# A change to a kernel

A Trainium2 kernel in raw Bass for eight cores. Each change is traced through the code before it is run; then its result is given, and at the end why.

## The reference

~~~python
import jax, jax.numpy as jnp
from jax import lax
import numpy as np
D_MODEL = 1024
BATCH = 2
SEQ = 8192
DEPTH = 1
CHUNK = 64
N_LEFT_CHUNKS = 8
BAND = (N_LEFT_CHUNKS + 1) * CHUNK
MIX_WIDTH = D_MODEL
CONV_WIDTH = MIX_WIDTH // 2
ATTN_WIDTH = MIX_WIDTH - CONV_WIDTH
HEAD_DIM = 64
N_HEADS = ATTN_WIDTH // HEAD_DIM
CONV_KERNEL = 31
MAX_REL = 128
D_FF = 2816
FFN_CONV_KERNEL = 3
IN_COLS = 2 * CONV_WIDTH + 3 * ATTN_WIDTH
EPS = 1e-6
NEG_INF = -1e30
kernel_name = "chunk_causal_conformer_hybrid_block"
def rms_norm(x, g):
    xf = x.astype(jnp.float32)
    y = xf * lax.rsqrt(jnp.mean(xf * xf, axis=-1, keepdims=True) + EPS)
    return (y * g.astype(jnp.float32)).astype(x.dtype)
def layer_norm(x, g, b):
    xf = x.astype(jnp.float32)
    mu = jnp.mean(xf, axis=-1, keepdims=True)
    xc = xf - mu
    var = jnp.mean(xc * xc, axis=-1, keepdims=True)
    y = xc * lax.rsqrt(var + EPS) * g.astype(jnp.float32) + b.astype(jnp.float32)
    return y.astype(x.dtype)
def causal_depthwise_conv(x, w, b):
    k = w.shape[0]
    c = x.shape[-1]
    y = lax.conv_general_dilated(
        x, w[:, None, :].astype(x.dtype), window_strides=(1,), padding=[(k - 1, 0)],
        dimension_numbers=("NWC", "WIO", "NWC"), feature_group_count=c)
    return y + b.astype(x.dtype)
def conformer_conv_group(a_val, a_gate, dw_w, dw_b, ln_g, ln_b):
    h = a_val * jax.nn.sigmoid(a_gate)
    h = causal_depthwise_conv(h, dw_w, dw_b)
    h = layer_norm(h, ln_g, ln_b)
    return jax.nn.silu(h)
def rel_bias_band(rel_table):
    i = np.arange(CHUNK)[:, None]
    j = np.arange(BAND)[None, :]
    rel = N_LEFT_CHUNKS * CHUNK + i - j
    idx = np.clip(rel, -MAX_REL, MAX_REL) + MAX_REL
    return rel_table[:, idx]
def chunked_band_attention(q, k, v, rel_table):
    b, t, _ = q.shape
    nc = t // CHUNK
    pad = N_LEFT_CHUNKS * CHUNK
    q = q.reshape(b, nc, CHUNK, N_HEADS, HEAD_DIM)
    def band(z):
        z = z.reshape(b, t, N_HEADS, HEAD_DIM)
        z = jnp.pad(z, ((0, 0), (pad, 0), (0, 0), (0, 0)))
        zc = z.reshape(b, nc + N_LEFT_CHUNKS, CHUNK, N_HEADS, HEAD_DIM)
        return jnp.concatenate([zc[:, s:s + nc] for s in range(N_LEFT_CHUNKS + 1)], axis=2)
    kb = band(k)
    vb = band(v)
    scale = HEAD_DIM ** -0.5
    scores = jnp.einsum("bnqhd,bnkhd->bhnqk", q, kb,
                        preferred_element_type=jnp.float32) * scale
    scores = scores + rel_bias_band(rel_table).astype(jnp.float32)[None, :, None]
    key_pos = (jnp.arange(nc)[:, None] - N_LEFT_CHUNKS) * CHUNK + jnp.arange(BAND)[None, :]
    valid = (key_pos >= 0)[None, None, :, None, :]
    scores = jnp.where(valid, scores, NEG_INF)
    p = jax.nn.softmax(scores, axis=-1)
    out = jnp.einsum("bhnqk,bnkhd->bnqhd", p.astype(vb.dtype), vb)
    return out.reshape(b, t, ATTN_WIDTH)
def conv_gated_ffn(u, w_up, dw_w, dw_b, w_down):
    h = u @ w_up
    h = causal_depthwise_conv(h, dw_w, dw_b)
    gate, val = jnp.split(h, 2, axis=-1)
    return (jax.nn.gelu(gate) * val) @ w_down
def setup_inputs(seed: int = 0) -> dict:
    key = jax.random.key(seed)
    ks = jax.random.split(key, 20)
    L = DEPTH
    nrm = jax.random.normal
    f32 = jnp.float32
    return {
        "x": nrm(ks[0], (BATCH, SEQ, D_MODEL), f32),
        "norm_mix_pre": 1.0 + 0.05 * nrm(ks[1], (L, D_MODEL), f32),
        "w_in": nrm(ks[2], (L, D_MODEL, IN_COLS), f32) * D_MODEL ** -0.5,
        "conv_dw_w": nrm(ks[3], (L, CONV_KERNEL, CONV_WIDTH), f32) * CONV_KERNEL ** -0.5,
        "conv_dw_b": 0.01 * nrm(ks[4], (L, CONV_WIDTH), f32),
        "conv_ln_g": 1.0 + 0.05 * nrm(ks[5], (L, CONV_WIDTH), f32),
        "conv_ln_b": 0.01 * nrm(ks[6], (L, CONV_WIDTH), f32),
        "rel_bias": 0.5 * nrm(ks[7], (L, N_HEADS, 2 * MAX_REL + 1), f32),
        "w_out": nrm(ks[8], (L, MIX_WIDTH, D_MODEL), f32) * MIX_WIDTH ** -0.5,
        "norm_mix_post": 1.0 + 0.05 * nrm(ks[9], (L, D_MODEL), f32),
        "norm_ffn_pre": 1.0 + 0.05 * nrm(ks[10], (L, D_MODEL), f32),
        "w_up": nrm(ks[11], (L, D_MODEL, 2 * D_FF), f32) * D_MODEL ** -0.5,
        "ffn_dw_w": nrm(ks[12], (L, FFN_CONV_KERNEL, 2 * D_FF), f32) * FFN_CONV_KERNEL ** -0.5,
        "ffn_dw_b": 0.01 * nrm(ks[13], (L, 2 * D_FF), f32),
        "w_down": nrm(ks[14], (L, D_FF, D_MODEL), f32) * D_FF ** -0.5,
        "norm_ffn_post": 1.0 + 0.05 * nrm(ks[15], (L, D_MODEL), f32),
    }
def reference(x, norm_mix_pre, w_in, conv_dw_w, conv_dw_b, conv_ln_g, conv_ln_b,
              rel_bias, w_out, norm_mix_post, norm_ffn_pre, w_up, ffn_dw_w, ffn_dw_b,
              w_down, norm_ffn_post):
    h = x
    for l in range(DEPTH):
        u = rms_norm(h, norm_mix_pre[l])
        proj = u @ w_in[l]
        a_val, a_gate, q, k, v = jnp.split(
            proj, np.cumsum([CONV_WIDTH, CONV_WIDTH, ATTN_WIDTH, ATTN_WIDTH]).tolist(), axis=-1)
        conv_out = conformer_conv_group(a_val, a_gate, conv_dw_w[l], conv_dw_b[l],
                                        conv_ln_g[l], conv_ln_b[l])
        attn_out = chunked_band_attention(q, k, v, rel_bias[l])
        mixed = jnp.concatenate([conv_out, attn_out], axis=-1) @ w_out[l]
        h = h + rms_norm(mixed, norm_mix_post[l])
        u = rms_norm(h, norm_ffn_pre[l])
        f = conv_gated_ffn(u, w_up[l], ffn_dw_w[l], ffn_dw_b[l], w_down[l])
        h = h + rms_norm(f, norm_ffn_post[l])
    return h
~~~

## The kernel

This version passes the check below. Parts that the changes do not touch are left out, as marked.

~~~python
import numpy as np
from contextlib import ExitStack
import concourse.bass as bass
import concourse.mybir as mybir
from concourse.bass_utils import run_bass_kernel_spmd
F32 = mybir.dt.float32
BF16 = mybir.dt.bfloat16
AF = mybir.ActivationFunctionType
ALU = mybir.AluOpType
D = 1024
NT = 21
NQ = 17
QC = NQ * 128
OWN = 2048
DFF = 2816
EPS = 1e-6
NB = 53200
GR = 128
FINE, FINE_END = 9216, 12288
NH = 260
NO = 257
class Sched:
    def __init__(self, nc, es):
# ... lines 24 to 27 left out
        self.sem = {e: es.enter_context(nc.semaphore("s_" + e)) for e in self.eng}
# ... lines 29 to 51 left out
        def walk(o, d):
            span = sum(s * (n - 1) for s, n in d) + esz
            full = esz
            for s, n in d:
                full *= n
            if not d or full * 2 >= span or span <= 2 * GR:
                runs.append((o, o + span))
                return
            s, n = d[0]
            for i in range(n):
                walk(o + i * s, d[1:])
# ... lines 63 to 74 left out
    def _need(self, e, tok, out):
        if tok is None:
            return
        sem, name, val, peng = tok
        if peng == "pe" and e == "pe":
            return
        if self.known[e].get(name, 0) >= val:
            return
        cur = out.get(name)
        if cur is None or cur[2] < val:
            out[name] = tok
    def _emit_waits(self, e, need):
        kn = self.known[e]
        for name, tok in need.items():
            if kn.get(name, 0) >= tok[2]:
                continue
            self.eng[e].wait_ge(tok[0], tok[2])
            kn[name] = tok[2]
            for n, v in self.snap.get((name, tok[2]), {}).items():
                if kn.get(n, 0) < v:
                    kn[n] = v
# ... lines 96 to 110 left out
    def _record(self, tok, rc, wc):
        for c in rc:
            r = self.rd.get(c)
            if r is None:
                r = self.rd[c] = {}
            cur = r.get(tok[1])
            if cur is None or cur[2] < tok[2]:
                r[tok[1]] = tok
        for c in wc:
            self.wr[c] = tok
            self.rd[c] = {}
    def _cl(self, aps):
        out = []
        for a in aps:
            out += self.cells(a)
        return out
    def op(self, e, fn, reads=(), writes=()):
        rc, wc = self._cl(reads), self._cl(writes)
        self._deps(e, rc, wc)
        ins = fn(self.eng[e])
        self.cnt[e] += 1
        ins.then_inc(self.sem[e], 1)
        tok = (self.sem[e], "s_" + e, self.cnt[e], e)
        self.snap[(tok[1], tok[2])] = dict(self.known[e])
        self._record(tok, rc, wc)
        self.ninst[e] += 1
    def mm(self, fn, reads=(), writes=(), last=True):
        e = "pe"
        rc, wc = self._cl(reads), self._cl(writes)
        self._deps(e, rc, wc)
        ins = fn(self.eng[e])
        self.ninst[e] += 1
        tok = (self.sem[e], "s_pe", self.cnt[e] + 1, e)
        if last:
            self.cnt[e] += 1
            ins.then_inc(self.sem[e], 1)
            self.snap[(tok[1], tok[2])] = dict(self.known[e])
        self._record(tok, rc, wc)
    def dma(self, q, slot, fn, reads=(), writes=()):
        if slot not in self.dsem:
            self.dsem[slot] = [self.es.enter_context(self.nc.semaphore("d_" + slot)), 0]
        rc, wc = self._cl(reads), self._cl(writes)
        self._deps(q, rc, wc, self.dlast.get(slot))
        ins = fn(self.eng[q])
        ds = self.dsem[slot]
        ins.then_inc(ds[0], 16)
        ds[1] += 16
        tok = (ds[0], "d_" + slot, ds[1], None)
        self.dlast[slot] = tok
        self.snap[(tok[1], tok[2])] = dict(self.known[q])
        self._record(tok, rc, wc)
def cat(*lists):
    out = []
    for l in lists:
        out += list(l)
    return out
def build_program():
    nc = bass.Bass("TRN2", target_bir_lowering=False)
    dr = lambda name, shape, dt=F32, kind="ExternalInput": nc.dram_tensor(name, shape, dt, kind=kind).ap()
# ... lines 170 to 184 left out
    h1s = nc.dram_tensor("h1s", [OWN, D], F32).ap()
    scr1 = nc.dram_tensor("scr1", [4, 128, 8, NH], BF16).ap()
    scr2 = nc.dram_tensor("scr2", [4, 8, 128, NO], F32).ap()
    with ExitStack() as es:
        S = Sched(nc, es)
        big = es.enter_context(nc.sbuf_tensor("big", [128, NB], F32))
        PS = es.enter_context(nc.psum_tensor("ps", [128, 8, 512], F32))
        def view(off, shape, dt):
            n = int(np.prod(shape))
            nb = n * (4 if dt == F32 else 2)
            assert off % 4 == 0 and nb % 4 == 0 and off + nb <= NB * 4, (off, nb)
            ap = big[:, off // 4:(off + nb) // 4]
            if dt != F32:
                ap = ap.bitcast(dt)
            if len(shape) == 2:
                ap = ap.rearrange("p (a b) -> p a b", a=shape[0])
            elif len(shape) == 3:
                ap = ap.rearrange("p (a b c) -> p a b c", a=shape[0], b=shape[1])
            return ap
# ... lines 204 to 206 left out
        gbA = view(1024, [1024], F32)
        gbB = view(5120, [1024], F32)
        cvt = view(9216, [40], F32)
        fdw = view(9600, [44, 4], F32)
# ... lines 211 to 215 left out
        def newstat():
            i = stat_i[0]
            stat_i[0] += 1
            assert stat_i[0] <= 448
            return stat[:, i:i + 1]
        E = view(12288, [8, 1024], BF16)
# ... lines 222 to 227 left out
        T = [view(64000 + i * 5120, [20, 16, 8], BF16) for i in range(4)]
# ... lines 229 to 235 left out
        zst = [view(108160 + i * 8320, [8 * NO], F32) for i in range(4)]
        mvr = [view(142080 + i * 1152, [NO], F32) for i in range(2)]
        cb_ring = [view(144384 + i * 1152, [2, NO], BF16) for i in range(3)]
        csq_ring = [view(147840 + i * 1152, [2, NO], BF16) for i in range(3)]
        cs2 = [view(o, [8 * NO], BF16) for o in (142080, 146304, 108160, 116480)]
        etmp = [view(o, [640], F32) for o in (101120, 103680, 60032)]
        uT = {2: view(124800, [8, 512], BF16), 1: view(132992, [8, 128], BF16), 0: view(135040, [8, 512], BF16)}
        for i in range(3):
            uT[3 + i] = view(176256 + i * 8192, [8, 512], BF16)
        W_qkv = view(151680, [8, 1536], BF16)
        wsh = view(200832, [160, 8], BF16)
        mexp = view(203392, [16, 8], BF16)
        W_glu = view(12288, [8, 1024], BF16)
        xring = [view((28672, 64000)[i // 4] + i % 4 * 4096, [1024], F32) for i in range(8)]
        ubr = [view(45056 + i * 2048, [1024], BF16) for i in range(4)]
        sigr = [view(53248 + i * 2048, [512], F32) for i in range(2)]
        junk1 = view(57344, [1024], BF16)
        wst = [view(o, [1024], F32) for o in (84480, 88576, 92672, 96768, 100864, 80384, 143232, 147328)]
        W_out = view(151680, [8, 1024], BF16)
        xt4 = [view(o, [1024], F32) for o in (172160, 176256, 168064)]
        h1r4 = [view(180352 + i * 4096, [1024], F32) for i in range(4)]
        ub4 = [view((196736, 198784, 202880)[i], [1024], BF16) for i in range(3)]
        junk4 = view(200832, [1024], BF16)
        u2T = view(12288, [8, 2052], BF16)
        W_down = view(45184, [22, 1024], BF16)
        act = view(90240, [22, 1024], BF16)
        NRING, PF = 8, 6
        wring = [view(135296 + i * 2048, [8, 128], BF16) for i in range(NRING)]
        tA = [view(151680 + i * 4224, [1026], F32) for i in range(3)]
        tB = view(176256, [1024], F32)
        xsb = [view(164352 + i * 4224, [1026], F32) for i in range(2)]
        h1f = [view(180352 + i * 4096, [1024], F32) for i in range(2)]
        ot = [view(188544 + i * 4096, [1024], F32) for i in range(2)]
        junkF = view(196736, [1024], BF16)
        edge = view(204928, [44, 2], F32)
        w_in_v = w_in_d.rearrange("(k p) c -> p k c", p=128)
        slot_of = lambda w: 12 if w == 0 else (w - 1) % 12
        psb = lambda b: PS[:, b, :]
        psb16 = lambda b: PS[:, b, :].bitcast(BF16)
        ring_i = [0]
        def nbank(n=6):
            i = ring_i[0] % n
            ring_i[0] += 1
            return i
        def rstd_from(ssq, out, n_feat, m=128):
            tmp = newstat()
            S.op("pool", lambda e: e.tensor_scalar(out=tmp[0:m, :], in0=ssq[0:m, :], scalar1=1.0 / n_feat, scalar2=EPS, op0=ALU.mult, op1=ALU.add),
                 [ssq], [tmp])
            S.op("pool", lambda e: e.tensor_tensor(out=out[0:m, :], in0=tmp[0:m, :], in1=nh1[0:m, :], op=ALU.pow), [tmp, nh1], [out])
        order = [5, 6, 7, 8, 9, 10, 11, 12, 4] + list(range(13, 21)) + [0, 1, 2, 3]
        pos = {w: i for i, w in enumerate(order)}
        grp_of = lambda w: 0 if w < 4 else (1 if w == 4 else 2 + (w - 5) // 4)
        g0_of = {0: 0, 1: 4, 2: 5, 3: 9, 4: 13, 5: 17}
        def x_dma(w, after=()):
            i = pos[w] % 8
            S.dma("sp", "xt%d" % i, lambda e: e.dma_start(out=xring[i], in_=xw[w * 128:(w + 1) * 128, :]), after, [xring[i]])
        def s1a(w):
            xt, ub = xring[pos[w] % 8], ubr[pos[w] % 4]
            ssq, r = newstat(), newstat()
            S.op("act", lambda e: e.activation(out=junk1, in_=xt, func=AF.Square, accum_out=ssq), [xt], [junk1, ssq])
            rstd_from(ssq, r, D)
            S.op("dve", lambda e: e.scalar_tensor_tensor(out=ub, in0=xt, scalar=r, in1=gbA, op0=ALU.mult, op1=ALU.mult),
                 [xt, r, gbA], [ub])
        def s1b(w):
            ub = ubr[pos[w] % 4]
            pt = psb16(6 + pos[w] % 2)
            for k in range(8):
                S.mm(lambda e, k=k: e.transpose(out=pt[:, k * 128:(k + 1) * 128], in_=ub[:, k * 128:(k + 1) * 128], identity=ident_b),
                     [ub[:, k * 128:(k + 1) * 128], ident_b], [pt], last=(k == 7))
        def s1c(w, eng="act"):
            pt = psb16(6 + pos[w] % 2)
            g = grp_of(w)
            j = w - g0_of[g]
            dst = uT[g][:, :, j * 128:(j + 1) * 128]
            if eng == "act":
                S.op("act", lambda e: e.copy(out=dst, in_=pt.rearrange("p (k t) -> p k t", k=8)), [pt], [dst])
            else:
                S.op("dve", lambda e: e.tensor_copy(out=dst, in_=pt.rearrange("p (k t) -> p k t", k=8)), [pt], [dst])
        S.op("pool", lambda e: e.memset(nh1, -0.5), [], [nh1])
        def wg_dma(k):
            S.dma("sp", "wg%d" % k, lambda e: e.dma_start(out=wst[k], in_=w_in_v[:, k, 0:1024]), [], [wst[k]])
        def wg_cast(k):
            S.op("dve", lambda e: e.tensor_copy(out=W_glu[:, k, :], in_=wst[k]), [wst[k]], [W_glu[:, k, :]])
        gcols = [((4 + c) * 128, c * 128) for c in range(4)]
        fbanks = list(range(6))
        def glu_first(ks, part):
            c0, N = ((0, 256), (256, 256), (0, 512))[part]
            for k in ks:
                for j in range(6):
                    col = gcols[j // 2][j % 2]
                    b = fbanks[j]
                    S.mm(lambda e, k=k, b=b, col=col: e.matmul(psb(b)[:, c0:c0 + N], lhsT=W_glu[:, k, col:col + 128], rhs=uT[2][:, k, c0:c0 + N],
                                                               start=(k == 0 and part == 0), stop=(k == 7), skip_group_check=True),
                         [W_glu[:, k, col:col + 128], uT[2][:, k, c0:c0 + N]], [psb(b)], last=(k == 7))
        g_row, ones = gbB[0:1, :], view(60032, [128], F32)[0:1, :]
        S.dma("act", "c_g0", lambda e: e.dma_start(out=g_row, in_=gvec_d[0:1, :]), [], [gbB])
        S.op("dve", lambda e: e.memset(ones, 1.0), [], [ones])
        for w in order[:4]:
# ... lines 334 to 341 left out
        for h_ in range(2):
            S.mm(lambda e, h_=h_: e.matmul(psb(4 + h_), lhsT=ones, rhs=g_row[:, h_ * 512:(h_ + 1) * 512], start=True, stop=True),
                 [ones, gbB], [psb(4 + h_)])
        S.op("dve", lambda e: e.tensor_copy(out=gbA.rearrange("p (a b) -> p a b", a=2), in_=PS[:, 4:6, :]), [PS[:, 4:6, :]], [gbA])
        S.op("dve", lambda e: e.tensor_copy(out=ident_b, in_=ident_f), [ident_f], [ident_b])
# ... lines 347 to 367 left out
        def adv_dma():
            if nxt[0] < len(order):
                x_dma(order[nxt[0]])
                nxt[0] += 1
        def adv_a():
            if nxt[1] < len(order):
                s1a(order[nxt[1]])
                nxt[1] += 1
        def hookfn(lim):
            def f():
                if nxt[2] < lim:
                    w = order[nxt[2]]
                    nxt[2] += 1
                    s1b(w)
                    s1c(w)
                    if lim > 8:
                        adv_a()
                        adv_dma()
                    if nxt[3] < 8:
                        k = nxt[3]
                        nxt[3] += 1
                        S.dma("pool", "wq%d" % k, lambda e: e.dma_start(out=W_qkv[:, k, :], in_=w_in_v[:, k, 1024:2560]), [], [W_qkv[:, k, :]])
            return f
        def glu(g, hook, first=False, only=None):
            lo = 96 if g == 1 else 0
            N = 32 if g == 1 else 512
# ... lines 394 to 396 left out
            def fin(c, bg, bv):
                sg = sigr[c % 2][:, :N]
                S.op("act", lambda e: e.activation(out=sg, in_=psb(bg)[:, :N], func=AF.Sigmoid), [psb(bg)], [sg])
                dst = hglu[:, c, :, n0:n0 + nn]
                S.op("dve", lambda e: e.tensor_tensor(out=dst, in0=psb(bv)[:, :N].rearrange("p (n s) -> p s n", s=8),
                                                      in1=sg.rearrange("p (n s) -> p s n", s=8), op=ALU.mult), [psb(bv), sg], [dst])
            def blk(col, b, ks):
                for k in ks:
                    S.mm(lambda e, k=k: e.matmul(psb(b)[:, :N], lhsT=W_glu[:, k, col:col + 128], rhs=rhs(k), start=(k == 0), stop=(k == 7)),
                         [W_glu[:, k, col:col + 128], rhs(k)], [psb(b)], last=(k == 7))
# ... lines 407 to 435 left out
        def build_T(cc):
            dst = T[cc % 4]
            S.op("dve", lambda e: e.tensor_tensor(out=dst, in0=wsh[:, cc * 20:(cc + 1) * 20, :].unsqueeze(2).to_broadcast([128, 20, 16, 8]),
                                                  in1=mexp.unsqueeze(1).to_broadcast([128, 20, 16, 8]), op=ALU.mult), [wsh, mexp], [dst])
# ... lines 440 to 463 left out
        def build_E(h):
            et = etmp[h % 3]
            S.op("act", lambda e: e.activation(out=E[:, h, 0:640], in_=et, func=AF.Exp), [et], [E[:, h, 0:640]])
            if h + 3 < 8:
                S.dma("pool", "eu%d" % (h % 3), lambda e: e.dma_start(out=et, in_=biasT_d[h + 3]), [], [et])
        def copy_E(h):
            S.op("dve", lambda e: e.tensor_copy(out=E[:, h, 640:1024], in_=E[:, h, 0:384]), [E[:, h, 0:384]], [E[:, h, 640:1024]])
# ... lines 471 to 478 left out
            def go():
                if eng == "act":
                    S.op("act", lambda e: e.copy(out=dst, in_=src), [src], [dst])
                else:
                    S.op("dve", lambda e: e.tensor_copy(out=dst, in_=src), [src], [dst])
# ... lines 484 to 487 left out
        def flush(age=0):
            while pend and pend[0][2] <= tick[0] - age:
                pend.pop(0)[1]()
        def proj(g, lo, N, col, bank):
            b = bank()
            for k in range(8):
                S.mm(lambda e, k=k: e.matmul(psb(b)[:, :N], lhsT=W_qkv[:, k, col:col + 128], rhs=uT[g][:, k, lo:lo + N], start=(k == 0), stop=(k == 7)),
                     [W_qkv[:, k, col:col + 128], uT[g][:, k, lo:lo + N]], [psb(b)], last=(k == 7))
            return b
        def qkv(g, bank, eng=None):
            nt = 1 if g == 1 else 4
            N = nt * 128
# ... lines 500 to 527 left out
        QL = 32
# ... lines 529 to 563 left out
        def halo_out():
            b = nbank()
            for c in range(4):
                S.mm(lambda e, c=c: e.transpose(out=psb16(b)[:, c * QL:(c + 1) * QL], in_=htok[0:QL, c * 128:(c + 1) * 128],
                                                identity=ident_b[0:QL, 0:QL]), [htok, ident_b], [psb(b)], last=(c == 3))
            dst = attn_h
            S.op("dve", lambda e: e.tensor_copy(out=dst, in_=psb16(b)[:, 0:4 * QL].rearrange("p (c t) -> p c t", c=4)), [psb(b)], [dst])
# ... lines 571 to 586 left out
        def conv_stats(u):
            for j in range(2):
                blk = 2 * u + j
                for bank, src in ((6, cb_ring[u % 3]), (7, csq_ring[u % 3])):
                    S.mm(lambda e, bank=bank, src=src, j=j: e.matmul(psb(bank)[:, :NO], lhsT=smat, rhs=src[:, j, :], start=(blk == 0), stop=(blk == 31)),
                         [smat, src[:, j, :]], [psb(bank)], last=(j == 1))
# ... lines 593 to 626 left out
        def center(q):
            z = cf[q // 2][:, 4 * (q % 2):4 * (q % 2) + 4, :]
            S.op("dve", lambda e: e.tensor_tensor(out=z, in0=z, in1=mean.unsqueeze(1).to_broadcast([128, 4, NO]), op=ALU.subtract), [z, mean], [z])
        def scale(q):
            z = cf[q // 2][:, 4 * (q % 2):4 * (q % 2) + 4, :]
            S.op("dve", lambda e: e.tensor_tensor(out=z, in0=z, in1=rstdv.unsqueeze(1).to_broadcast([128, 4, NO]), op=ALU.mult), [z, rstdv], [z])
        def z_store(cc):
            S.dma("sp", "cst%d" % cc, lambda e: e.dma_start(out=scr2[cc].rearrange("b q n -> q b n"), in_=cf[cc]),
                  [cf[cc]], [("scr2", cc)])
        def z_load(cc):
            S.dma("sp", "cld%d" % cc, lambda e: e.dma_start(out=zst[cc].rearrange("p (r n) -> p r n", r=8),
                                                            in_=scr2[cc].rearrange("b (c r) n -> (b c) r n", r=8)),
                  [("scr2", cc)], [zst[cc]])
        def silu(cc):
            for q in range(2):
                S.op("act", lambda e, q=q: e.activation(out=cs2[cc][:, 4 * NO * q:4 * NO * (q + 1)], in_=zst[cc][:, 4 * NO * q:4 * NO * (q + 1)], func=AF.Silu,
                                                        scale=cvt[:, 32 + cc:33 + cc], bias=cvt[:, 36 + cc:37 + cc]),
                     [zst[cc], cvt], [cs2[cc]])
        def reorder(cc, q):
            cv = cs2[cc].rearrange("p (r n) -> p r n", r=8)
            S.op("dve", lambda e: e.tensor_copy(out=conv_outT[:, cc, 1024 * q:1024 * (q + 1)].rearrange("p (n r) -> p n r", r=8),
                                                in_=cv[:, :, 1 + 128 * q:129 + 128 * q].rearrange("p r n -> p n r")),
                 [cs2[cc]], [conv_outT[:, cc, 1024 * q:1024 * (q + 1)]])
            if q:
                S.op("dve", lambda e: e.tensor_copy(out=conv_h[:, cc, :].unsqueeze(2), in_=cv[:, 6:8, 0:1]), [cs2[cc]], [conv_h[:, cc, :]])
        def silu_all():
            for cc in range(4):
                silu(cc)
                fill_now[0](2, "dve")
                if 1 <= cc < 3:
                    reorder(cc - 1, 0)
                    reorder(cc - 1, 1)
        hooks, late_hooks = {}, {}
        fill_now = [None]
        def at(step, f, *a, late=False):
            (late_hooks if late else hooks).setdefault(step, []).append(lambda: f(*a))
        CSTEP = [0, 1, 2, 3, 5, 6, 7, 8, 10, 11, 12, 13, 15, 16, 17, 18]
# ... lines 664 to 666 left out
        SIL = 32
        AGE = 2
# ... lines 669 to 676 left out
        def gbank():
            gen_i[0] += 1
            b = 4 + gen_i[0] % 2
            while any(x[0] == b for x in pend):
                pend.pop(0)[1]()
            return b
        PACKS = [(4, [(0, 0, 1), (5, 1, 3)]), (3, [(1, 0, 2), (6, 2, 2)]), (2, [(2, 0, 3), (7, 3, 1)]), (1, [(3, 0, 4)]), (0, [(4, 0, 4)])]
        atok = lambda h: attn_tok[:, :, h * 64:(h + 1) * 64]
        def atok_out(g, c, b=None):
            if b is None:
                b = gbank()
            for n in range(4):
                S.mm(lambda e, n=n: e.transpose(out=psb16(b)[:, n * 128:(n + 1) * 128], in_=attn_tok[:, n, c * 128:(c + 1) * 128], identity=ident_b),
                     [attn_tok[:, n, c * 128:(c + 1) * 128], ident_b], [psb(b)], last=(n == 3))
            dst = attn_outT[:, c, 512 * (g - 2):512 * (g - 1)]
            pend.append((b, lambda: S.op("dve", lambda e: e.tensor_copy(out=dst, in_=psb16(b)[:, 0:512]),
                                         [psb(b)], [dst]), tick[0]))
# ... lines 694 to 697 left out
        NS = len(steps)
        fillers = {g: qkv(g + 1, gbank) for g in (2, 3, 4)}
        cur = [2]
        def fill(n, mode=None):
            flip[1], flip[2] = mode or ("act" if cur[0] == 2 else "alt"), True
            for _ in range(n):
                next(fillers[cur[0]], None)
            flip[2] = False
        fill_now[0] = fill
        def score(si):
            g, hp, pk = steps[si]
            n0 = g0_of[g]
            e0, segs = PACKS[pk]
            pp = sp2[si % 2]
            for hh in range(2):
                p0 = hh * 64
                o_ = 0
                for x, (j, i0, ni) in enumerate(segs):
                    kk = slot_of(n0 - 4 + j) * 128
                    S.mm(lambda e, hh=hh, p0=p0, kk=kk, o_=o_, i0=i0, ni=ni, x=x: e.matmul(
                        pp[:, hh, o_:o_ + ni * 128], lhsT=kT[p0:p0 + 64, hp, kk:kk + 128], rhs=qT[g % 2][p0:p0 + 64, hp, i0 * 128:(i0 + ni) * 128],
                        start=(x == 0), stop=(x == len(segs) - 1), skip_group_check=True),
                         [kT[:, hp, kk:kk + 128], qT[g % 2][:, hp, i0 * 128:(i0 + ni) * 128]], [pp[:, hh, :]],
                         last=(hh == 1 and x == len(segs) - 1))
                    o_ += ni * 128
        def av(si):
            g, hp, pk = steps[si]
            n0 = g0_of[g]
            e0, segs = PACKS[pk]
            pT = pT_ring[si % 3]
            for hh in range(2):
                h = 2 * hp + hh
                x = 0
                for (j, i0, ni) in segs:
                    for i in range(i0, i0 + ni):
                        S.mm(lambda e, hh=hh, h=h, x=x, i=i, j=j: e.matmul(
                            obank[hh][:, i * 65:i * 65 + 65], lhsT=pT[:, hh, x * 128:(x + 1) * 128], rhs=V1[:, slot_of(n0 - 4 + j), h, :],
                            start=(pk == 0 and x == 0), stop=(pk == 4 and x == 3), skip_group_check=True),
                             [pT[:, hh, x * 128:(x + 1) * 128], V1[:, slot_of(n0 - 4 + j), h, :]], [obank[hh]], last=(x == 3))
                        x += 1
            if pk == 4:
# ... lines 739 to 742 left out
                S.op("dve", lambda e: e.tensor_tensor(out=dst.rearrange("p n (h d) -> p h n d", h=2), in0=ov[:, :, :, 0:64],
                                                      in1=rd.to_broadcast([128, 2, 4, 64]), op=ALU.mult), cat(obank, [rden]), [dst])
        def per(s):
            g, si = steps[s][0], s % 20
            if g == 2:
                return 1 if si % 2 == 0 else 0
            if g == 3:
                return 1 if si in (2, 5, 8, 11) else 0
            if g == 4:
                return 1 if si % 5 != 0 and si < 16 else 0
            return 0
        w_out_v = w_out_d.rearrange("(k p) c -> p k c", p=128)
        def load_wout():
            assert next(fillers[4], None) is None
            for k in range(8):
                S.dma("pool", "wo%d" % k, lambda e, k=k: e.dma_start(out=W_out[:, k, :], in_=w_out_v[:, k, :]), [], [W_out[:, k, :]])
            S.dma("act", "c_g2", lambda e: e.dma_start(out=gbA, in_=gvec_d[2:3, :].partition_broadcast(128)), [], [gbA])
            S.dma("act", "c_g1", lambda e: e.dma_start(out=gbB, in_=gvec_d[1:2, :].partition_broadcast(128)), [], [gbB])
        at(59, load_wout, late=True)
        score(0)
        score(1)
        fill(3)
        for s in range(NS):
            cur[0], hp, pk = steps[s]
            e0, segs = PACKS[pk]
            pp, pT = sp2[s % 2], pT_ring[s % 3]
            S.op("act", lambda e: e.activation(out=pT, in_=pp, func=AF.Exp, scale=0.125), [pp], [pT])
            S.op("dve", lambda e: e.tensor_tensor(out=pT, in0=pT, in1=E[:, 2 * hp:2 * hp + 2, e0 * 128:(e0 + 4) * 128], op=ALU.mult),
                 [pT, E[:, 2 * hp:2 * hp + 2, e0 * 128:(e0 + 4) * 128]], [pT])
            for f in hooks.pop(s, []):
# ... lines 773 to 785 left out
        av(NS - 1)
        assert not hooks and not late_hooks
        w_up_v = w_up_d.rearrange("(k p) c -> p k c", p=128)
        w_down_v = w_down_d.rearrange("(f p) c -> p f c", p=128)
        seq = [(H, j, iv) for H in range(2) for j in range(22) for iv in range(2)]
        def load_wup(si):
            H, j, iv = seq[si]
            cbk = (22 + j) if iv else j
            sl = si % NRING
            S.dma("pool", "wup%d" % sl, lambda e: e.dma_start(out=wring[sl], in_=w_up_v[:, :, cbk * 128:(cbk + 1) * 128]), [], [wring[sl]])
        pair = lambda i: 2 * ((i + 1) % 3)
        rows = lambda i: 128 if i else 2
        def a4_s0(i):
            xt, m = xt4[i % 3], rows(i)
            src_x = xw[640 + 128 * (i - 1):640 + 128 * i, :] if i else xw[638:640, :]
            S.dma("sp", "xu%d" % (i % 3), lambda e: e.dma_start(out=xt[0:m, :], in_=src_x), [], [xt])
            for half in range(2):
                bk = pair(i) + half
                for k in range(8):
                    if i:
                        src = (conv_outT if k < 4 else attn_outT)[:, k % 4, 128 * (i - 1):128 * i]
                    else:
                        src = conv_h[:, k, :] if k < 4 else attn_h[:, k - 4, QL - 2:QL]
                    S.mm(lambda e, k=k, half=half, src=src, bk=bk: e.matmul(psb(bk)[0:m, :], lhsT=src, rhs=W_out[:, k, half * 512:(half + 1) * 512],
                                                                            start=(k == 0), stop=(k == 7)),
                         [src, W_out[:, k, half * 512:(half + 1) * 512]], [psb(bk)], last=(k == 7))
        def a4_s1(i):
            m = rows(i)
            pp = PS[0:m, pair(i):pair(i) + 2, :]
            xt, h1 = xt4[i % 3][0:m, :], h1r4[i % 4][0:m, :]
            ssq, r = newstat(), newstat()
            S.op("act", lambda e: e.activation(out=junk4[0:m, :].rearrange("p (a b) -> p a b", a=2), in_=pp, func=AF.Square, accum_out=ssq[0:m, :]),
                 [pp], [junk4, ssq])
            rstd_from(ssq, r, D, m)
            for half in range(2):
                hs = slice(half * 512, (half + 1) * 512)
                S.op("dve", lambda e, half=half, hs=hs: e.scalar_tensor_tensor(out=h1[:, hs], in0=pp[:, half, :], scalar=r[0:m, :], in1=gbB[0:m, hs],
                                                                               op0=ALU.mult, op1=ALU.mult), [psb(pair(i) + half), r, gbB[:, hs]], [h1[:, hs]])
            S.op("dve", lambda e: e.tensor_tensor(out=h1, in0=h1, in1=xt, op=ALU.add), [h1, xt], [h1])
        def a4_s2(i):
            m = rows(i)
            h1, ub = h1r4[i % 4][0:m, :], ub4[i % 3][0:m, :]
            if i >= 1:
                S.dma("sp", "h1w%d" % (i % 4), lambda e: e.dma_start(out=h1s[(i - 1) * 128:i * 128, :], in_=h1), [h1], [("h1s", i - 1)])
            ssq, r = newstat(), newstat()
            S.op("act", lambda e: e.activation(out=junk4[0:m, :], in_=h1, func=AF.Square, accum_out=ssq[0:m, :]), [h1], [junk4, ssq])
            rstd_from(ssq, r, D, m)
            S.op("dve", lambda e: e.scalar_tensor_tensor(out=ub, in0=h1, scalar=r[0:m, :], in1=gbA[0:m, :], op0=ALU.mult, op1=ALU.mult), [h1, r, gbA], [ub])
        def a4_s2b(i):
            m = rows(i)
            ub = ub4[i % 3][0:m, :]
            pt = psb16(6 + i % 2)
            for k in range(8):
                S.mm(lambda e, k=k: e.transpose(out=pt[:, k * 128:k * 128 + m], in_=ub[:, k * 128:(k + 1) * 128], identity=ident_b[0:m, 0:m]),
                     [ub, ident_b], [pt], last=(k == 7))
        def a4_s3(i):
            pt = psb16(6 + i % 2)
            ptv = pt.rearrange("p (k t) -> p k t", k=8)
            if i >= 1:
                dst = u2T[:, :, 2 + 128 * (i - 1):2 + 128 * i]
                S.op("act", lambda e: e.copy(out=dst, in_=ptv), [pt], [("u2", i)])
            else:
                S.op("act", lambda e: e.activation(out=u2T[:, :, 0:2], in_=ptv[:, :, 0:2], func=AF.Identity, scale=flag), [pt, flag], [u2T, ("u2", 0)])
        def a4_iter(t):
            if 0 <= t - 6 < NQ:
                a4_s3(t - 6)
            if 0 <= t - 5 < NQ:
                a4_s2b(t - 5)
            if 0 <= t - 3 < NQ:
                a4_s2(t - 3)
            if 0 <= t - 1 < NQ - 1:
                a4_s1(t - 1)
            if t < NQ:
                a4_s0(t)
        for t in range(NQ):
            if t == 2:
                atok_out(5, 3, 7)
                flush()
            a4_iter(t)
            if t == 8:
                for si in range(PF):
                    load_wup(si)
        tailq = list(range(NQ, NQ + 6))
        PU = [PS[:, 3 * i:3 * i + 3, :] for i in range(2)]
        PU2 = [PS[:, 2 * i:2 * i + 2, :] for i in range(3)]
        PD = PS[:, 6:8, :]
        def emit_wdown(H):
            for i in range(8):
                tile = H * 8 + i
                pd3 = PD if i % 2 == 0 else PU2[1]
                pdv = pd3.rearrange("p a b -> p (a b)")
                order_ = [(half, f) for f in range(22) for half in range(2)] if i == 0 else [(half, f) for half in range(2) for f in range(22)]
                for half, f in order_:
                    lt = act[:, f, i * 128:(i + 1) * 128]
                    rh = W_down[:, f, half * 512:(half + 1) * 512]
                    S.mm(lambda e, lt=lt, rh=rh, half=half, f=f: e.matmul(pd3[:, half, :], lhsT=lt, rhs=rh, start=(f == 0), stop=(f == 21)),
                         [lt, rh], [pd3[:, half, :]], last=(f == 21))
                hr, oo = h1f[tile % 2], ot[tile % 2]
                S.dma("sp", "h1r%d" % (tile % 2), lambda e: e.dma_start(out=hr, in_=h1s[tile * 128:(tile + 1) * 128, :]), [("h1s", tile)], [hr])
                if tile == 15:
                    emit_last(pd3, hr, oo)
                    continue
                ssq, r = newstat(), newstat()
                S.op("act", lambda e: e.activation(out=junkF, in_=pdv, func=AF.Square, accum_out=ssq), [pd3], [junkF, ssq])
                rstd_from(ssq, r, D)
                S.op("dve", lambda e: e.scalar_tensor_tensor(out=oo, in0=pdv, scalar=r, in1=gbB, op0=ALU.mult, op1=ALU.mult), [pd3, r, gbB], [oo])
                S.op("dve", lambda e: e.tensor_tensor(out=oo, in0=oo, in1=hr, op=ALU.add), [oo, hr], [oo])
                S.dma("sp", "ow%d" % (tile % 2), lambda e: e.dma_start(out=out_d[tile * 128:(tile + 1) * 128, :], in_=oo), [oo], [("out", tile)])
        def emit_last(pd3, hr, oo):
            cs_ = [newstat(), newstat()]
            t0, t1, r = newstat(), newstat(), newstat()
            hs = [slice(0, 512), slice(512, 1024)]
            for h_ in range(2):
                S.op("act", lambda e, h_=h_: e.activation(out=junkF[:, hs[h_]], in_=pd3[:, h_, :], func=AF.Square, accum_out=cs_[h_]),
                     [pd3[:, h_, :]], [junkF[:, hs[h_]], cs_[h_]])
                S.op("dve", lambda e, h_=h_: e.tensor_tensor(out=oo[:, hs[h_]], in0=pd3[:, h_, :], in1=gbB[:, hs[h_]], op=ALU.mult),
                     [pd3[:, h_, :], gbB[:, hs[h_]]], [oo[:, hs[h_]]])
            S.op("pool", lambda e: e.tensor_scalar(out=t0, in0=cs_[0], scalar1=1.0 / D, scalar2=EPS, op0=ALU.mult, op1=ALU.add), [cs_[0]], [t0])
            S.op("dve", lambda e: e.tensor_scalar(out=t1, in0=cs_[1], scalar1=1.0 / D, scalar2=t0, op0=ALU.mult, op1=ALU.add), [cs_[1], t0], [t1])
            S.op("pool", lambda e: e.tensor_tensor(out=r, in0=t1, in1=nh1, op=ALU.pow), [t1, nh1], [r])
            for h_ in range(2):
                S.op("dve", lambda e, h_=h_: e.scalar_tensor_tensor(out=oo[:, hs[h_]], in0=oo[:, hs[h_]], scalar=r, in1=hr[:, hs[h_]],
                                                                    op0=ALU.mult, op1=ALU.add), [oo[:, hs[h_]], r, hr[:, hs[h_]]], [oo[:, hs[h_]]])
                S.dma(("sp", "act")[h_], "owl%d" % h_, lambda e, h_=h_: e.dma_start(out=out_d[15 * 128:16 * 128, hs[h_]], in_=oo[:, hs[h_]]),
                      [oo[:, hs[h_]]], [("outl", h_)])
        u2keys = [[("u2", i) for i in range(9)], [("u2", i) for i in range(8, 17)]]
        pending = [None]
        for si, (H, j, iv) in enumerate(seq):
            if si + PF < len(seq):
                load_wup(si + PF)
            if 2 <= si < 24:
                f = si - 2
                S.dma("pool", "wd%d" % f, lambda e, f=f: e.dma_start(out=W_down[:, f, :], in_=w_down_v[:, f, :]), [], [W_down[:, f, :]])
            if si == 10:
                S.dma("act", "c_g3", lambda e: e.dma_start(out=gbB, in_=gvec_d[3:4, :].partition_broadcast(128)), [], [gbB])
            b0 = 1024 * H
            cbk = (22 + j) if iv else j
            wr = wring[si % NRING]
            if H == 0:
                pu, nv, m0, mw = PU[si % 2], 3, 0, 342
            else:
                pu, nv, m0, mw = PU2[(0, 2, 1)[(si - 44) % 3]], 2, 2, 512
            kv = [(k, v) for v in range(nv) for k in range(8)] if si < 2 else [(k, v) for k in range(8) for v in range(nv)]
            for k, v in kv:
                c0 = b0 + m0 + mw * v
                rh = u2T[:, k, c0:c0 + mw]
                S.mm(lambda e, k=k, v=v, rh=rh: e.matmul(pu[:, v, 0:mw], lhsT=wr[:, k, :], rhs=rh, start=(k == 0), stop=(k == 7)),
                     [wr[:, k, :]] + u2keys[H], [pu[:, v, :]], last=(k == 7 and v == nv - 1))
            if si == 0:
                a4_s1(NQ - 1)
            ta, xs = tA[si % 3], xsb[si % 2]
            p3 = lambda ap: ap[:, m0:1026].rearrange("p (v m) -> p v m", v=nv)
            S.op("act", lambda e: e.copy(out=p3(xs), in_=pu[:, :, 0:mw]), [pu], [xs[:, m0:1026]])
            if H == 0:
                S.op("pool", lambda e: e.tensor_copy(out=edge[:, cbk, :], in_=xs[:, 1024:1026]), [xs], [edge])
            else:
                S.op("pool", lambda e: e.tensor_copy(out=xs[:, 0:2], in_=edge[:, cbk, :]), [edge], [xs[:, 0:2]])
            S.op("act", lambda e: e.activation(out=p3(ta), in_=pu[:, :, 0:mw], func=AF.Identity, scale=fdw[:, cbk, 2:3], bias=fdw[:, cbk, 3:4]),
                 [pu, fdw], [ta])
            S.op("dve", lambda e: e.scalar_tensor_tensor(out=tB, in0=xs[:, 1:1025], scalar=fdw[:, cbk, 1:2], in1=ta[:, 2:1026], op0=ALU.mult, op1=ALU.add),
                 [xs, fdw, ta], [tB])
            S.op("dve", lambda e: e.scalar_tensor_tensor(out=ta[:, 2:1026], in0=xs[:, 0:1024], scalar=fdw[:, cbk, 0:1], in1=tB, op0=ALU.mult, op1=ALU.add),
                 [xs, fdw, tB], [ta])
            av_ = act[:, j, :]
            if tailq and si % 2 == 0:
                a4_iter(tailq.pop(0))
            if pending[0] is not None:
                pending[0]()
            if not iv:
                pending[0] = lambda av_=av_, ta=ta: S.op("act", lambda e: e.activation(out=av_, in_=ta[:, 2:1026], func=AF.Gelu_apprx_tanh), [ta], [av_])
            else:
                pending[0] = lambda av_=av_, ta=ta: S.op("dve", lambda e: e.tensor_tensor(out=av_, in0=av_, in1=ta[:, 2:1026], op=ALU.mult), [av_, ta], [av_])
            if j == 21 and iv:
                pending[0]()
                pending[0] = None
# ... lines 961 to 966 left out
_CACHE = {}
# ... lines 968 to 998 left out
def kernel(**inputs):
# ... lines 1000 to 1002 left out
    for c in range(8):
# ... lines 1004 to 1011 left out
        in_maps.append(m)
    if "nc" not in _CACHE:
        _CACHE["nc"] = build_program()
    nc, dbg = _CACHE["nc"]
# ... lines 1016 to 1023 left out
~~~

## The check

Each version is built for the chip and then run in the instruction-level simulator with its race detector on. The run must end, and the outputs must be finite and agree with the reference within bounds. A version can fail by a data race, a semaphore race, a deadlock, NaN or inf, wrong values, a read of memory that it has not written, or a refusal by the build. The simulator fills memory that was never written with NaN and refuses most reads of bytes that still belong to an earlier tile. The race detector takes semaphore waits and drains, with what follows from them, as order. Queue order serves between TensorE's matmuls and transposes, except in the row-tile case below; on another engine it does not order a compute instruction's write after an earlier compute instruction's read, whatever the distance. It also counts as data races, when nothing orders them, two engines on one PSUM bank and 32-partition quadrant, reads included; two matmuls from different row tiles of one tiling mode into one bank and quadrant; and two Pool instructions in which different Q7 cores both read or both write the same 16 partitions, the cores being counted from each operand's start partition. A wait on an engine's compute instruction covers its earlier compute instructions. Most reads of SBUF or PSUM bytes last written under another tensor's name are refused, padding included.

## Change 1, to the kernel above

~~~diff
--- before.py
+++ after.py
@@ -251,23 +251,23 @@
         sigr = [view(53248 + i * 2048, [512], F32) for i in range(2)]
         junk1 = view(57344, [1024], BF16)
         wst = [view(o, [1024], F32) for o in (84480, 88576, 92672, 96768, 100864, 80384, 143232, 147328)]
-        W_out = view(151680, [8, 1024], BF16)
-        xt4 = [view(o, [1024], F32) for o in (172160, 176256, 168064)]
-        h1r4 = [view(180352 + i * 4096, [1024], F32) for i in range(4)]
-        ub4 = [view((196736, 198784, 202880)[i], [1024], BF16) for i in range(3)]
-        junk4 = view(200832, [1024], BF16)
+        W_out = view(176256, [8, 1024], BF16)
+        xt4 = [view(o, [1024], F32) for o in (151680, 155776, 159872)]
+        h1r4 = [view(o, [1024], F32) for o in (163968, 168064, 172160, 201472)]
+        ub4 = [view(108160 + i * 2048, [1024], BF16) for i in range(3)]
+        junk4 = view(114304, [1024], BF16)
         u2T = view(12288, [8, 2052], BF16)
         W_down = view(45184, [22, 1024], BF16)
         act = view(90240, [22, 1024], BF16)
         NRING, PF = 8, 6
         wring = [view(135296 + i * 2048, [8, 128], BF16) for i in range(NRING)]
-        tA = [view(151680 + i * 4224, [1026], F32) for i in range(3)]
-        tB = view(176256, [1024], F32)
-        xsb = [view(164352 + i * 4224, [1026], F32) for i in range(2)]
-        h1f = [view(180352 + i * 4096, [1024], F32) for i in range(2)]
-        ot = [view(188544 + i * 4096, [1024], F32) for i in range(2)]
-        junkF = view(196736, [1024], BF16)
-        edge = view(204928, [44, 2], F32)
+        tA = [view(176256 + i * 4224, [1026], F32) for i in range(3)]
+        tB = view(197376, [1024], F32)
+        xsb = [view(188928 + i * 4224, [1026], F32) for i in range(2)]
+        h1f = [view(151680 + i * 4096, [1024], F32) for i in range(2)]
+        ot = [view(159872 + i * 4096, [1024], F32) for i in range(2)]
+        junkF = view(168064, [1024], BF16)
+        edge = view(205568, [44, 2], F32)
         w_in_v = w_in_d.rearrange("(k p) c -> p k c", p=128)
         slot_of = lambda w: 12 if w == 0 else (w - 1) % 12
         psb = lambda b: PS[:, b, :]
@@ -809,27 +809,34 @@
                     S.mm(lambda e, k=k, half=half, src=src, bk=bk: e.matmul(psb(bk)[0:m, :], lhsT=src, rhs=W_out[:, k, half * 512:(half + 1) * 512],
                                                                             start=(k == 0), stop=(k == 7)),
                          [src, W_out[:, k, half * 512:(half + 1) * 512]], [psb(bk)], last=(k == 7))
+        rr = {}
         def a4_s1(i):
             m = rows(i)
             pp = PS[0:m, pair(i):pair(i) + 2, :]
-            xt, h1 = xt4[i % 3][0:m, :], h1r4[i % 4][0:m, :]
+            h1 = h1r4[i % 4][0:m, :]
             ssq, r = newstat(), newstat()
             S.op("act", lambda e: e.activation(out=junk4[0:m, :].rearrange("p (a b) -> p a b", a=2), in_=pp, func=AF.Square, accum_out=ssq[0:m, :]),
                  [pp], [junk4, ssq])
             rstd_from(ssq, r, D, m)
-            for half in range(2):
-                hs = slice(half * 512, (half + 1) * 512)
-                S.op("dve", lambda e, half=half, hs=hs: e.scalar_tensor_tensor(out=h1[:, hs], in0=pp[:, half, :], scalar=r[0:m, :], in1=gbB[0:m, hs],
-                                                                               op0=ALU.mult, op1=ALU.mult), [psb(pair(i) + half), r, gbB[:, hs]], [h1[:, hs]])
-            S.op("dve", lambda e: e.tensor_tensor(out=h1, in0=h1, in1=xt, op=ALU.add), [h1, xt], [h1])
-        def a4_s2(i):
+            S.op("dve", lambda e: e.tensor_tensor(out=h1.rearrange("p (a b) -> p a b", a=2), in0=pp, in1=gbB[0:m, :].rearrange("p (a b) -> p a b", a=2),
+                                                  op=ALU.mult), [pp, gbB], [h1])
+            rr[i] = r
+        def a4_s1b(i):
             m = rows(i)
-            h1, ub = h1r4[i % 4][0:m, :], ub4[i % 3][0:m, :]
+            xt, h1, r = xt4[i % 3][0:m, :], h1r4[i % 4][0:m, :], rr[i]
+            S.op("dve", lambda e: e.scalar_tensor_tensor(out=h1, in0=h1, scalar=r[0:m, :], in1=xt, op0=ALU.mult, op1=ALU.add), [h1, xt, r], [h1])
             if i >= 1:
                 S.dma("sp", "h1w%d" % (i % 4), lambda e: e.dma_start(out=h1s[(i - 1) * 128:i * 128, :], in_=h1), [h1], [("h1s", i - 1)])
+        def a4_sq(i):
+            m = rows(i)
+            h1 = h1r4[i % 4][0:m, :]
             ssq, r = newstat(), newstat()
             S.op("act", lambda e: e.activation(out=junk4[0:m, :], in_=h1, func=AF.Square, accum_out=ssq[0:m, :]), [h1], [junk4, ssq])
             rstd_from(ssq, r, D, m)
+            rr[i] = r
+        def a4_s2(i):
+            m = rows(i)
+            h1, ub, r = h1r4[i % 4][0:m, :], ub4[i % 3][0:m, :], rr[i]
             S.op("dve", lambda e: e.scalar_tensor_tensor(out=ub, in0=h1, scalar=r[0:m, :], in1=gbA[0:m, :], op0=ALU.mult, op1=ALU.mult), [h1, r, gbA], [ub])
         def a4_s2b(i):
             m = rows(i)
@@ -847,16 +854,9 @@
             else:
                 S.op("act", lambda e: e.activation(out=u2T[:, :, 0:2], in_=ptv[:, :, 0:2], func=AF.Identity, scale=flag), [pt, flag], [u2T, ("u2", 0)])
         def a4_iter(t):
-            if 0 <= t - 6 < NQ:
-                a4_s3(t - 6)
-            if 0 <= t - 5 < NQ:
-                a4_s2b(t - 5)
-            if 0 <= t - 3 < NQ:
-                a4_s2(t - 3)
-            if 0 <= t - 1 < NQ - 1:
-                a4_s1(t - 1)
-            if t < NQ:
-                a4_s0(t)
+            for lag, f in ((7, a4_s3), (6, a4_s2b), (1, a4_s1), (2, a4_s1b), (3, a4_sq), (4, a4_s2), (0, a4_s0)):
+                if 0 <= t - lag < NQ and not (t >= NQ and lag == 1):
+                    f(t - lag)
         for t in range(NQ):
             if t == 2:
                 atok_out(5, 3, 7)
@@ -865,7 +865,7 @@
             if t == 8:
                 for si in range(PF):
                     load_wup(si)
-        tailq = list(range(NQ, NQ + 6))
+        tailq = list(range(NQ, NQ + 7))
         PU = [PS[:, 3 * i:3 * i + 3, :] for i in range(2)]
         PU2 = [PS[:, 2 * i:2 * i + 2, :] for i in range(3)]
         PD = PS[:, 6:8, :]
@@ -913,8 +913,9 @@
         for si, (H, j, iv) in enumerate(seq):
             if si + PF < len(seq):
                 load_wup(si + PF)
-            if 2 <= si < 24:
-                f = si - 2
+            for f in range(22):
+                if 2 + f * 36 // 22 != si:
+                    continue
                 S.dma("pool", "wd%d" % f, lambda e, f=f: e.dma_start(out=W_down[:, f, :], in_=w_down_v[:, f, :]), [], [W_down[:, f, :]])
             if si == 10:
                 S.dma("act", "c_g3", lambda e: e.dma_start(out=gbB, in_=gvec_d[3:4, :].partition_broadcast(128)), [], [gbB])
~~~

### Trace

**Step 1. Inventory of the hunks.**
- Views: `W_out` moves to 176256–192640, and `xt4` to 151680–163968. `h1r4` moves to 163968, 168064, 172160 and 201472. `ub4` is 108160–114304, `junk4` 114304–116352.
- Views for the FFN: `tA` 176256–188928, `xsb` 188928–197376, `tB` 197376–201472, `h1f` 151680–159872, `ot` 159872–168064, `junkF` 168064–170112, `edge` 205568–205920.
- `a4_s1` and `a4_s2` are split into `a4_s1`, `a4_s1b`, `a4_sq` and `a4_s2`, with the dict `rr`. `a4_iter` uses lags 0 to 7, and `tailq` has 7 entries.
- `W_down` loads are spread by `2 + f * 36 // 22`.

**Step 2. W_out loaded early over uT.** `load_wout` runs at step 59 and writes 176256–192640, which is `uT[3]` (176256–184448) and `uT[4]` (184448–192640). Does anything still read those? `fillers` holds qkv(3), qkv(4) and qkv(5). `cur[0]` is 4 for steps 40–59, and the 12 fills that `per` gives in those steps complete qkv(5). `uT[5]` begins at 192640, exactly where `W_out` ends. A persistent `kT`, `qT` or `V1` cannot sit there, because it would have been live together with `uT[3]` and `uT[4]`. The earlier PE reads are recorded per cell, so the DMA waits for them. This closes.

**Step 3. xt4 and h1r4[0..2] in 151680–176256.** This is exactly `W_qkv` (151680 + 24576 = 176256). The last reader is qkv(5), finished by step 59. The old `W_out` overwrote the first 16384 bytes at the same step. The first new write is `a4_s0(0)` at t=0, after `av(NS - 1)`.

**Step 4. h1r4[3] and edge.** Slot 3 is 201472–205568. It covers most of `wsh` (200832–203392) and all of `mexp` (203392–203648), which serve the convolution only. Its first write is `a4_s1(3)` at t=4. The old `edge` ended at 205280, so 205280–205920 is newly used, and the definitions that might lie there are left out. Could `conv_outT` or `attn_outT` be there? Each is 4×2048 bf16 = 16384 bytes, while 205280 to the end at 212800 is 7520 bytes, and the old views already used the bytes below. `conv_h` and `attn_h` are read only by `a4_s0(0)` at t=0, before either new write. The statistics columns are not printed with an offset. The range `FINE, FINE_END = 9216, 12288` leaves 12288 − 10304 = 1984 bytes after `fdw`, and 448 columns need 1792, which fits. The printed lines show no conflict.

**Step 5. ub4 and junk4 at 108160–116352.** That range lies inside `zst[0]` (108160–116384), and `cs2[2]` is 108160–112272. `reorder(2, …)` must precede the first `ub4` write at t=4. Hooks are all emptied by `assert not hooks and not late_hooks` before A4 starts. Could an output matrix lie there? `cs2[2]` and `cs2[3]` (from 116480) are sources of `reorder` into `conv_outT`, and the gap between them is only 4208 bytes. `attn_tok` and `attn_outT` are in use while `zst[0]` holds its data, so they are elsewhere.

These bytes also lie inside `act`, whose row j begins at 90240 + 2048j. `ub4[0]` meets rows 8 and 9, and `junk4` meets rows 11 and 12. The tail pops at si = 0, 2, …, 12, where j is at most 6. The first write of row 8 is the Gelu emitted at si=17. The last `ub4` read is `a4_s2b(16)` at t=22, si=10. Every access also carries cells, so hardware order follows program order. No overlap of lifetimes remains.

**Step 6. Rings under the new lags.** For tile i, s0 is at t=i, s1 at i+1, s1b at i+2, sq at i+3, s2 at i+4, s2b at i+6 and s3 at i+7.
- `xt4` (3): tile 0 is read at t=2 and slot 0 is refilled by `a4_s0(3)` at t=3.
- `h1r4` (4): tile 0 is last read at t=4 and slot 0 is rewritten by `a4_s1(4)` at t=5. The `h1w` DMA read is recorded too.
- `ub4` (3): tile 0 is written at t=4 and read at t=6. Tile 3 overwrites it at t=7.
- `rr[i]`: s1 sets it, s1b reads it, sq replaces it and s2 reads it, each in a separate t.

Middle trip t=10: s3(3), s2b(4), s1(9), s1b(8), sq(7), s2(6), s0(10). Transposes use bank 6 for tile 4 while tile 3 is drained from bank 7. The matmul pair for tile 10 is 2·(11%3)=4, last used by tile 7, drained at t=8.

**Step 7. The tail.** `a4_s1(16)` is called at si=0, and `not (t >= NQ and lag == 1)` keeps it from a second run at t=17. At si=0 iteration 17 runs s1b(15), sq(14) and s2(13). Slot 0, written by s1(16), was last read by s2(12) at t=16. At si=2, t=18 runs s1b(16) with `rr[16]` set. t=23 at si=12 runs s3(16). H=0 needs keys u2 0–8, and s3(8) ran at t=15. H=1 begins at si=44. Banks: pair(15) is 2,3 and s1(15) was issued at t=16, before si=0 writes 0–2. pair(16) is 4,5, and s1(16) precedes si=1, which writes 3–5.

`gbB` is replaced at si=10, and its last A4 read is s1(16) at si=0. `gbA` is never replaced after `load_wout`. The statistics count per tile stays 3 + 3.

**Step 8. PSUM bank sharing in a4_s1.** The old DVE read used `r`, which came from the ACT Square through Pool, so it followed ACT. The new `tensor_tensor` has reads `[pp, gbB]` and write `[h1]`, with no `r`. The Square also reads `pp`. Are two engines now on one bank unordered? The Trainium skill's PSUM page says ScalarE-read against VectorE-read on one bank and quadrant raises a collision. The only guard would be in `_deps`, which is left out.

The printed code does bear on it. `emit_last` emits a Square on `pd3[:, h_, :]` and at once a DVE `tensor_tensor` with reads `[pd3[:, h_, :], gbB[:, hs[h_]]]`. No data links the two, since `oo` and `gbB` have no tie to that Square. The detector counts reads and that version is clean, so the wait must come from read-read ordering of PSUM cells in `_deps`. The new pair has the same token shape: ACT reads the two banks, then DVE reads them. It gets the same wait. This rests on inference about an unseen line, though a tight one.

**Step 9. Operands and arithmetic.** `tensor_tensor` takes one PSUM and one SBUF input, shape [m,2,512], fp32 output to SBUF, which is legal on VectorE. The `scalar_tensor_tensor` in s1b reads `h1` and `xt`, both starting at partition 0, with exact in-place output. The value is (mixed·g)·r + x, the same as before up to rounding. The RAW from s1 to s1b on DVE is covered, since `_need` exempts only `pe`.

**Step 10. W_down and FFN views.** f=0 gives si 2, f=11 gives 20 and f=21 gives 2+34=36. The values are distinct and all come before `emit_wdown(0)`, after si=43. `tA` over `W_out` is written after `a4_s0(16)`, whose PE reads are recorded. `h1f`, `ot` and `junkF` reuse `xt4` and `h1r4` only after si=43, and the tail ends at si=12. `tB` ends at 201472, where `h1r4[3]` begins, and that slot ends where `edge` begins.

**Step 11. Waits.** Every wait names a token of an instruction emitted earlier. The PE groups in `a4_s0` and `a4_s2b` each close with `last` before any other engine waits. No cycle can form, and no new semaphore slot is added.

**Step 12. Weighing.** The riskiest new access is the DVE read of `pp` beside the ACT Square. It is closed by the ordering that `emit_last` shows to exist. Second is the unseen content of 205280–205920. No printed line leads to a failure, so the forecast is that the version will pass.

Verdict before the run: it passes the check (chance of passing: 89 in 100).

### Result

The version passed the check. It also gave the right result on a Trainium2 chip.

## Why change 1 passed

A near version gave wrong values:

~~~text
output 0 (2, 8192, 1024): relative error 2.442e-01 (under 2e-2 is asked for); farthest at (1, 2018, 681): 4.537746906280518 for -5.448890209197998
~~~

From that version to this one:

~~~diff
--- before.py
+++ after.py
@@ -252,9 +252,9 @@
         junk1 = view(57344, [1024], BF16)
         wst = [view(o, [1024], F32) for o in (84480, 88576, 92672, 96768, 100864, 80384, 143232, 147328)]
-        W_out = view(151680, [8, 1024], BF16)
-        xt4 = [view(o, [1024], F32) for o in (172160, 176256, 168064)]
-        h1r4 = [view(180352 + i * 4096, [1024], F32) for i in range(4)]
-        ub4 = [view((196736, 198784, 202880)[i], [1024], BF16) for i in range(3)]
-        junk4 = view(200832, [1024], BF16)
+        W_out = view(176256, [8, 1024], BF16)
+        xt4 = [view(o, [1024], F32) for o in (151680, 155776, 159872)]
+        h1r4 = [view(o, [1024], F32) for o in (163968, 168064, 172160, 201472)]
+        ub4 = [view(108160 + i * 2048, [1024], BF16) for i in range(3)]
+        junk4 = view(114304, [1024], BF16)
         u2T = view(12288, [8, 2052], BF16)
         W_down = view(45184, [22, 1024], BF16)
@@ -262,11 +262,11 @@
         NRING, PF = 8, 6
         wring = [view(135296 + i * 2048, [8, 128], BF16) for i in range(NRING)]
-        tA = [view(151680 + i * 4224, [1026], F32) for i in range(3)]
-        tB = view(176256, [1024], F32)
-        xsb = [view(164352 + i * 4224, [1026], F32) for i in range(2)]
-        h1f = [view(180352 + i * 4096, [1024], F32) for i in range(2)]
-        ot = [view(188544 + i * 4096, [1024], F32) for i in range(2)]
-        junkF = view(196736, [1024], BF16)
-        edge = view(204928, [44, 2], F32)
+        tA = [view(176256 + i * 4224, [1026], F32) for i in range(3)]
+        tB = view(197376, [1024], F32)
+        xsb = [view(188928 + i * 4224, [1026], F32) for i in range(2)]
+        h1f = [view(151680 + i * 4096, [1024], F32) for i in range(2)]
+        ot = [view(159872 + i * 4096, [1024], F32) for i in range(2)]
+        junkF = view(168064, [1024], BF16)
+        edge = view(205568, [44, 2], F32)
         w_in_v = w_in_d.rearrange("(k p) c -> p k c", p=128)
         slot_of = lambda w: 12 if w == 0 else (w - 1) % 12
~~~

The easiest place to break is the residual row tile still needed after the FFN starts. `a4_s1b` now reads `xt4[i % 3]` one iteration after `a4_s1`. Iteration 18 pops at si=2, so `a4_s1b(16)` reads `xt4[1]` after the FFN has written `tB` at si 0, 1 and 2.

In the near version `xt4[1]` and `tB` are both 176256–180352. Tile 16 therefore adds conv partial sums in place of x. `S.op` hands the cells of its reads and writes to `_deps`, which orders them only against accesses already emitted, so the read of `xt4[1]` follows the `tB` write and shows as finite wrong values, not as a race.

The message fits. Tile 16 covers own rows 1920–2047, and row 2018 lies there. One tile in 16 wrong gives an error near sqrt(1/16) = 0.25, against 2.442e-01 reported. Tile 15 escapes: its `xt4[0]` (172160–176256) is read at si=0, before `xsb[1]` (168576–172680) is first written at si=1.

Here `xt4` is 151680–163968, while `tA`, `xsb` and `tB` fill 176256–201472. Only `h1f` and `ot` reuse those bytes, after si=43. The kernel before the change was safe with the shared bytes because `a4_s1(NQ - 1)` read x at si=0 before the `tB` write. The deciding rule, that recorded order does not keep a value alive, comes from the code.

The trace in hindsight. The forecast was right. Step 10 decided it, with the ranges of step 1: `h1f`, `ot` and `junkF` touch the A4 buffers only after si=43, and the tail ends at si=12. Step 7 placed `s1b(16)` at si=2, but no step compared `xt4[1]` with `tB` there, and step 12 ranked the PSUM read first instead. Step 8 rested on `_deps`, steps 4 and 5 partly on left-out views and hooks. The result settles both doubts of step 12: the DVE read of `pp` beside the ACT Square, and the content of 205280–205920.

To carry over. When a pipeline stage is moved later so that its tail runs inside the next phase, list for each tail iteration the buffers it still reads and compare their bytes with every buffer the next phase has already written; automatic waits on bytes order such an overwrite but do not preserve the value.
